# A change to a kernel

A Trainium2 kernel in raw Bass. Each change is traced through the code before it is run; then its result is given, and at the end why.

## The inputs

From the reference program:

~~~python
D_MODEL = 1024
BATCH = 1
SEQ = 1024
DEPTH = 1
DEC_BATCH = 8
DEC_SEQ = 4
PAST_LEN = 4096
PAGE_SIZE = 128
LRU_WIDTH = 768
LRU_BLOCKS = 12
LRU_BLOCK = LRU_WIDTH // LRU_BLOCKS
CONV_W = 4
RG_C = 8.0
SSM_WIDTH = 512
SSM_GROUP = 16
SSM_GROUPS = SSM_WIDTH // SSM_GROUP
SSM_STATE = 64
ATTN_HEADS = 12
HEAD_DIM = 64
ATTN_WIDTH = ATTN_HEADS * HEAD_DIM
DILATED_GROUPS = ((128, 1), (512, 4), (2048, 16))
W_MAX = max(w for w, _ in DILATED_GROUPS)
Q_BLOCK = 128
N_BRANCH = 3
D_FF = 4 * D_MODEL
IN_COLS = LRU_WIDTH + SSM_WIDTH + 3 * ATTN_WIDTH + N_BRANCH * D_MODEL
SPLITS = (LRU_WIDTH, LRU_WIDTH + SSM_WIDTH, LRU_WIDTH + SSM_WIDTH + ATTN_WIDTH,
          LRU_WIDTH + SSM_WIDTH + 2 * ATTN_WIDTH, LRU_WIDTH + SSM_WIDTH + 3 * ATTN_WIDTH)
RMS_EPS = 1e-6
NEG_INF = -1e30
kernel_name = 'hybrid_rglru_s5_dilated_attn_decode_step'
~~~

The reference program's inputs, by name, type and shape:

~~~text
x_prompt: float32 [1, 1024, 1024]
x_sample: float32 [8, 4, 1024]
state_conv: float32 [1, 8, 3, 768]
state_lru: float32 [1, 8, 768]
state_ssm_re: float32 [1, 8, 32, 64]
state_ssm_im: float32 [1, 8, 32, 64]
cache_k: float32 [1, 8, 2048, 12, 64]
cache_v: float32 [1, 8, 2048, 12, 64]
norm_pre_mix: float32 [1, 1024]
norm_post_mix: float32 [1, 1024]
norm_pre_mlp: float32 [1, 1024]
norm_post_mlp: float32 [1, 1024]
w_in: float32 [1, 1024, 6656]
conv_w: float32 [1, 4, 768]
conv_b: float32 [1, 768]
lru_wr: float32 [1, 12, 64, 64]
lru_br: float32 [1, 12, 64]
lru_wi: float32 [1, 12, 64, 64]
lru_bi: float32 [1, 12, 64]
lru_lambda: float32 [1, 768]
ssm_lambda_re: float32 [1, 32, 64]
ssm_lambda_im: float32 [1, 32, 64]
ssm_log_dt: float32 [1, 32]
ssm_b_re: float32 [1, 32, 64, 16]
ssm_b_im: float32 [1, 32, 64, 16]
ssm_c_re: float32 [1, 32, 16, 64]
ssm_c_im: float32 [1, 32, 16, 64]
ssm_d: float32 [1, 32, 16]
glu_w: float32 [1, 512, 1024]
glu_b: float32 [1, 1024]
w_proj_a: float32 [1, 768, 1024]
w_proj_b: float32 [1, 512, 1024]
w_proj_c: float32 [1, 768, 1024]
w_out: float32 [1, 1024, 1024]
mlp_w1: float32 [1, 1024, 4096]
mlp_w2: float32 [1, 4096, 1024]
~~~

## The kernel

This version passes the check below. Parts that the changes do not touch are left out, as marked.

~~~python
from contextlib import ExitStack
import numpy as np
import concourse.bass as bass
from concourse import mybir
F32 = mybir.dt.float32
F32R = mybir.dt.float32r
ALU = mybir.AluOpType
ACT = mybir.ActivationFunctionType
P = 128
D = 1024
KD = D // P
T = 1024
NB, TS = 8, 4
NS = NB * TS
N = T + NS
NBLK, BLK = 3, (T + NS) // 3
LRU, S5W, AW, DFF = 768, 512, 768, 4096
HEADS, HD = 12, 64
HP = HEADS // 2
CW = 4
G, GC, NST = 32, 16, 64
J = G // 2
L = 8
C = T // L
EPS = 1e-6
# ... lines 26 to 35 left out
T_U, T_XA, T_Q, T_K, T_V = S5W // P, LRU // P, HP, HP, HP
# ... lines 37 to 55 left out
T_NAMES = ["11", "t1", "t2", "22", "t3", "21", "t4"]
# ... lines 57 to 62 left out
HALF, QUART = N // 2, N // 4
# ... lines 64 to 68 left out
OUT_BANKS = 6
# ... lines 70 to 114 left out
PER = len(STEP_TILES)
NG = PER * HP
# ... lines 117 to 135 left out
    first = 0
# ... lines 137 to 141 left out
def wait(eng, sem, value):
    if isinstance(value, int) and value <= 0:
        return
    eng.wait_ge(sem, value)
class Steps:
    def __init__(self, eng, sem):
        self.eng, self.sem, self.n, self.base = eng, sem, 0, 0
# ... lines 149 to 167 left out
class Resumed:
    def __init__(self, sem, left):
        self.sem, self.left = sem, left
def past(eng, r, n):
    if n > 0:
        eng.wait_ge(r.sem, r.left + n)
def hybrid_layer(nc, t):
    v, s, pe = nc.vector, nc.scalar, nc.tensor
    with ExitStack() as ctx:
# ... lines 177 to 180 left out
        def own(name, shape, dt=F32):
            return ctx.enter_context(nc.sbuf_tensor(name, shape, dt))
# ... lines 183 to 185 left out
        zeros = own("zeros", [P, KD * P // 2])
        stage = own("stage", [P, 2, N])
        ident = own("ident", [P, P])
        ones = own("ones", [P, P])
# ... lines 190 to 194 left out
        ROW = 4 * N
        AREA = 2 * KD * ROW
# ... lines 197 to 200 left out
        def at(area, off, name, shape, dt=F32):
            start, size = areas[area]
            assert off + 4 * int(np.prod(shape[1:])) <= size, name
            return nc.alloc_sbuf_tensor_at(name, shape, dt, offset=start + off)
        op_hi = at("A", 0, "op_hi", [P, KD, N], F32R)
        op_lo = at("A", AREA // 2, "op_lo", [P, KD, N], F32R)
        hid_hi = at("B", 0, "hid_hi", [P, 2 * FCH, N], F32R)
        hid_lo = at("B", AREA // 2, "hid_lo", [P, 2 * FCH, N], F32R)
        acc = at("R", 0, "acc", [P, KD, N])
        resid = at("A", 0, "resid", [P, KD, N])
        mop_hi, mop_lo = hid_hi, hid_lo
        def weight_slot(off, name):
            return (at("A", off, name + "_hi", [P, KD, P], F32R), at("A", off + KD * P * 4, name + "_lo", [P, KD, P], F32R))
        out_w = [weight_slot(6 * ROW, "ow0"), weight_slot(AREA // 2 + 6 * ROW, "ow1"), (w_hi[:, 0], w_lo[:, 0]), (w_hi[:, 1], w_lo[:, 1]),
                 weight_slot(0, "ow4"), weight_slot(8192, "ow5"), weight_slot(16384, "ow6"), weight_slot(AREA // 2, "ow7")]
        ps = ctx.enter_context(nc.psum_tensor("ps", [P, 8, 512], F32))
        up_w = out_w[0:2]
        early_w = [(at("B", 2 * n * KD * P * 4, f"early{n}_hi", [P, KD, P], F32R),
                    at("B", (2 * n + 1) * KD * P * 4, f"early{n}_lo", [P, KD, P], F32R)) for n in range(2)]
        first_w = [out_w[2], out_w[3]] + up_w
# ... lines 221 to 228 stand in the diff
            return slice(q * BLK, (q + 1) * BLK)
        QB, KH = 4096, FCH * HALF * 4
        def operand_pair(area, off, name):
            return (at(area, off, name + "_hi", [P, FCH, HALF], F32R), at(area, off + KH, name + "_lo", [P, FCH, HALF], F32R))
        up_op = {"11": operand_pair("A", 0, "u11"), "22": operand_pair("A", 4 * ROW, "u22"),
                 "t1": operand_pair("A", 8 * ROW, "ut1"), "t2": operand_pair("A", 12 * ROW, "ut2"),
                 "t3": operand_pair("B", 4 * ROW, "ut3"), "21": operand_pair("B", 8 * ROW, "u21"),
                 "t4": operand_pair("B", 12 * ROW, "ut4")}
# ... lines 237 to 239 left out
        q_b = [{"11": w_raw[:, 0], "22": w_raw[:, 1], "12": quad("B", 0, "q12"), "21": quad("B", QB, "q21"),
                "s1": quad("B", 2 * QB, "q_s1"), "s2": quad("B", 3 * QB, "q_s2")},
               {"11": quad("B", 8 * ROW, "r11"), "21": quad("B", 8 * ROW + QB, "r21"), "22": quad("B", 8 * ROW + 2 * QB, "r22"),
                "s1": quad("B", 8 * ROW + 3 * QB, "r_s1"), "s2": quad("B", 12 * ROW, "r_s2"), "12": quad("B", 12 * ROW + QB, "r12")}]
# ... lines 244 to 275 left out
        h_d = nc.dram_tensor("tmp_h", (NP * len(SUPER), P, FCH * HALF), F32, kind="Internal").ap()
        hp_d = nc.dram_tensor("tmp_hp", (2, P, N), F32, kind="Internal").ap()
# ... lines 278 to 354 left out
        pre_rstd = own("pre_rstd", [P, N])
# ... lines 356 to 370 left out
        bias = at("BR", 12288, "bias", [P, T])
# ... lines 372 to 400 left out
        nbias = at("BR", 73728, "nbias", [P, QUADS, NS])
        mxs = at("BR", 73984, "mxs", [P, 4])
        yos = at("BR", 100000, "yos", [P, HP, NB, TS])
        def banks(x):
            return ps[:, 4 * x:4 * x + 4, 0:QUART]
# ... lines 406 to 411 stand in the diff
            return ap.rearrange("p (b n) -> p b n", b=NBLK)
        def pset(b):
            return ps[:, 3 * b:3 * b + 3, 0:BLK]
        w_loaded = sems("w_loaded", 2)
        w_split = sems("w_split", 2)
# ... lines 417 to 419 left out
        act_own, dve_own = sem("act_own"), sem("dve_own")
# ... lines 421 to 423 left out
        class NormSems:
            def __init__(self, name, tiles):
                self.t = tiles
                self.sq = sem(name + "_sq")
                self.added = sem(name + "_added")
                self.sum = sem(name + "_sum")
                self.rs = sem(name + "_rs")
# ... lines 431 to 435 left out
        n_mix, n_pre, n_ff = (NormSems(x, t_late) for x in ("n_mix", "n_pre", "n_ff"))
# ... lines 437 to 445 left out
        lru_xc, lru_mm, lru_sig, lru_u, lru_sq, lru_h = (
            sem("lru_" + x) for x in ("xc", "mm", "sig", "u", "sq", "h"))
# ... lines 448 to 451 left out
        at_s, at_max, at_p, at_den, at_pn, at_t, at_even, at_odd, at_pv, at_o = (
# ... lines 453 to 468 left out
        x2_done, x2_in, y_done, y_out = (sem(x) for x in ("x2_done", "x2_in", "y_done", "y_out"))
# ... lines 470 to 473 left out
        o_half, out_mm, out_kept = sem("o_half"), sem("out_mm"), sem("out_kept")
        quad_in = [dict(zip(("11", "12", "21", "22"), x)) for x in (
            (Resumed(s0_in, 16), Resumed(bias_in, 16 * RES), Resumed(st_out, 32), Resumed(yos_out, 16)),
            (Resumed(qk_in, 32), Resumed(vn_in, 16), Resumed(tab_in, 128), Resumed(s5_par_in, 64)))]
        xq_in, j_in = Resumed(us_in, 16 * 2 * TS), Resumed(lru_in[0], 80 * (T_XA // 2))
        t_raw_in = [Resumed(x, 16 * (S5_N // 2)) for x in ug_in]
        h_out = Resumed(toep_in[0], 16 * L * (S5_N // 2))
        t_out = [Resumed(toep_in[1], 16 * L * (S5_N // 2)), Resumed(const_in, 64)]
        w_sum, w_high, w_low = Resumed(sa_zero, 1), Resumed(sa_q, 1), Resumed(sa_vt, 1)
        w_low_two = Resumed(sa_norm, ROUNDS)
        entry, kept_act, kept_dve = Resumed(sa_vn, 1), Resumed(us_zero, 1), Resumed(lam_e, 1)
        t_made, x_made = Resumed(lam_a, 1), Resumed(d5p, 1)
        squared, y22_made = Resumed(sa_pt, ROUNDS), Resumed(sa_ot, ROUNDS)
# ... lines 487 to 492 stand in the diff
        def down_banks(u):
            return banks(u).rearrange("p (m z) n -> p m z n", m=2)
        def kept(eng, j, u):
            if j < 0:
                past(eng, kept_dve, K0 - 1 + u)
# ... lines 498 to 518 left out
        def _(sy):
            def weights(i):
                for b in range(2):
                    wait(sy, w_split[b], i)
                    src = t["w"].rearrange("(i b) p k -> i b p k", b=2)
                    src = src[i, b] if isinstance(i, int) else src[bass.ds(i, 1), b].rearrange("a p k -> p (a k)")
                    sy.dma_start(w_raw[:, b], src).then_inc(w_loaded[b], 16)
# ... lines 526 to 528 left out
            def u_store(i):
                for b in range(2):
                    sy.wait_ge(n_in.added, KD + 2 * i + b + 1)
                    for g in range(P // GC):
                        sy.dma_start(by_group(u_rows)[:, :, P // GC * (2 * i + b) + g],
                                     stage[g * GC:(g + 1) * GC, b, 0:T].rearrange("p (t n) -> p t n", t=L)).then_inc(stored[b], 16)
                    sy.dma_start(u_new[(2 * i + b) * P:(2 * i + b + 1) * P], stage[:, b, T:N]).then_inc(stored[b], 16)
# ... lines 536 to 584 left out
            def lru_load(m):
                z = lru_ld[m % 2]
                wait(sy, lru_xc, m)
                wait(sy, lru_h, m - 1)
                for dst, src in ((lru_x[:, CW - 1:], t["keep"][R_XA + m, :, 0:T]),
# ... lines 590 to 593 left out
                    sy.dma_start(dst, src).then_inc(lru_in[m % 2], 16)
# ... lines 595 to 684 left out
            def glu_load(k):
                to = glu_src[k]
# ... lines 687 to 764 left out
            def plain_store(n):
                sy.wait_ge(hid_f, n + 1)
                c, low, k = n // FCH, n % FCH < 2, n // FCH * N + n % 2 * HALF
                for half in range(2):
                    to = hp_d[c][:, n % 2 * HALF:(n % 2 + 1) * HALF] if low and half else h_d[T_NAMES.index(
                        "11" if low else "2" + str(half + 1))][:, k:k + HALF]
                    sy.dma_start(to, stage[:, 1, half * HALF:(half + 1) * HALF]).then_inc(h_out.sem, 16)
            def up_quad(g, name):
                first = up_tile(UPS[g]) + (2 if name[0] == "2" else 0)
                c = (int(name[1]) - 1) * FCH * P
                to = up_source(g, name)
# ... lines 776 to 778 left out
            def down_quad(n, u, name):
                c = (int(name[0]) - 1) * FCH * P + (int(name[1]) - 1) * 2 * P
                to = quads(n, u)[name].rearrange("p (t c k) -> p t c k", t=2, c=2)
# ... lines 782 to 785 left out
            def t_store(g, name):
# ... lines 787 to 791 left out
                src = o_11[g % 2] if name == "11" else o_t[name]
# ... lines 793 to 845 left out
            def job_load(c):
# ... lines 847 to 851 left out
                for name in ("22", "12", "11", "21"):
                    src = hp_d[c] if name == "12" else h_d[T_NAMES.index(name)][:, c * N:(c + 1) * N]
# ... lines 854 to 1038 left out
        def _(act):
# ... lines 1040 to 1112 left out
            def s5_acts(name, c):
                j0, nj = S5_JS[c]
                n = nj * P
                if name == "turn":
                    act.wait_ge(s5_turned, c + 1)
                    s.activation(wtt[:, :, j0:j0 + nj].rearrange("p a j m -> p a (j m)"), ps[:, 6:8, 0:n], ACT.Copy).then_inc(s5_wtt, 1)
# ... lines 1119 to 1136 left out
            def lru_acts(name, m):
# ... lines 1138 to 1142 left out
                elif name == "gate_s":
                    act.wait_ge(lru_mm, 3 * m + 2)
                    s.activation(lru_a[:, T:N], ps[:, 6, 0:NS], ACT.Sigmoid, bias=par[:, 5:6]).then_inc(lru_sig, 1)
                    s.activation(lru_i[:, T:N], ps[:, 6, NS:2 * NS], ACT.Sigmoid, bias=par[:, 6:7]).then_inc(lru_sig, 1)
                    act.wait_ge(lru_sig, 5 * m + 3)
                    s.activation(lru_a[:], lru_a[:], ACT.Tanh, scale=lru_k[:, m:m + 1]).then_inc(lru_sig, 1)
# ... lines 1149 to 1151 left out
                elif name == "root":
                    act.wait_ge(lru_u, m + 1)
                    s.activation(lru_b[:], lru_b[:], ACT.Sqrt).then_inc(lru_sq, 1)
            def sample_acts(name, r):
                if name == "v_turn":
                    act.wait_ge(sa_vt, 1)
                    s.activation(vnew[:].rearrange("p (a h) m -> p a (h m)", a=2), ps[0:NS, 6:8, 0:3 * P], ACT.Copy).then_inc(sa_vn, 1)
                elif name == "exp":
                    act.wait_ge(sa_nb, r + 1)
                    s.activation(sms[:], sms[:], ACT.Exp, bias=mxs[:, 1:2], scale=SCALE, accum_out=mxs[:, 2:3]).then_inc(sa_p, 1)
                elif name == "p_turn":
                    act.wait_ge(sa_t, r + 1)
                    s.activation(pts[:].rearrange("p j m -> p (j m)"), ps[:, 6:8, :].rearrange("p b n -> p (b n)"),
                                 ACT.Copy).then_inc(sa_pt, 1)
# ... lines 1166 to 1179 left out
            act.wait_ge(lru_stored, 16 * T_XA)
# ... lines 1181 to 1187 left out
            def at_copy(g):
# ... lines 1189 to 1191 left out
                s.activation(pt[:, q - 1, 0, 0:n].rearrange("p j m -> p (j m)"), ps[:, 4, 0:n * P], ACT.Copy).then_inc(at_even, 1)
            def at_values(w, k):
                to = vn[:, w % 2, 0:4] if k == 0 else v_far[w % 2][:, 0]
# ... lines 1195 to 1197 left out
                s.activation(to.rearrange("p j m -> p (j m)"), ps[:, 4, :], ACT.Copy).then_inc(at_even, 1)
            def glu_high(k):
# ... lines 1200 to 1202 left out
                s.activation(gop_hi[k][:, T:N].rearrange("p (b t) -> p t b", t=TS),
                             glu_src[k][:, T:N].rearrange("p (t b) -> p t b", t=TS), ACT.Copy).then_inc(op_h, 1)
# ... lines 1205 to 1219 left out
            for n in range(K_B):
                act.wait_ge(mm_ready[0], USES[P_GLU] + n + 1)
                wait(act, glu_y, n)
                s.activation(blocks(prod_t[:, 0]), pset(0), ACT.Sigmoid, bias=glu_b[:, 1, n:n + 1]).then_inc(mm_free[0], 1)
                act.wait_ge(glu_y, n + 1)
                s.activation(op_hi[:, K_B + n], prod_t[:, 1], ACT.Copy).then_inc(glu_h, 1)
            def operand(dst, first, k):
                act.wait_ge(op_in[k % 2], 16 * ((first - K_B) // 2 + k // 2 + 1))
                s.activation(dst[:, k], stage[:, k % 2], ACT.Copy).then_inc(op_h, 1)
# ... lines 1229 to 1233 left out
            def out_high(n):
# ... lines 1235 to 1240 left out
                s.activation(out_w[n][0][:].rearrange("p k m -> p (k m)"), w_raw[:, b], ACT.Copy).then_inc(o_half, 1)
            for k in range(KD):
                if k >= 5:
                    out_high(k - 5)
                if k == KD - 1:
                    out_high(3)
                    for q in range(NBLK):
                        act.wait_ge(merged, 2 * KD + k + q + 1)
                        s.activation(hid_hi[:, k, piece(q)], acc[:, k, piece(q)], ACT.Copy).then_inc(o_hi, 1)
                else:
                    act.wait_ge(merged, 2 * KD + k + 1)
                    s.activation(hid_hi[:, k], acc[:, k], ACT.Copy).then_inc(o_hi, 1)
            for n in range(4, KD):
                out_high(n)
            def up_high(n):
                act.wait_ge(w_loaded[n % 2], 16 * (P_MLP + n // 2 + 1))
                act.wait_ge(out_mm, (NBLK - 1) * KD + n + 1)
                s.activation(first_w[n][0][:].rearrange("p k m -> p (k m)"), w_raw[:, n % 2], ACT.Copy).then_inc(o_half, 1)
            def out_kept_tile(q, pos):
                n, x = OUT_ORDER[q][pos], q * KD + pos
                act.wait_ge(out_mm, x + 1)
                if x in (0, KD - 1):
                    act.wait_ge(o_lo, KD + (NBLK - 1 if x else 0))
                s.activation(acc[:, n, piece(q)], ps[:, x % OUT_BANKS, 0:BLK], ACT.Copy).then_inc(out_kept, 1)
                wait(act, n_mix.added, x - 1)
                s.activation(mix_sq[:, x % 2], ps[:, x % OUT_BANKS, 0:BLK], ACT.Square).then_inc(n_mix.sq, 1)
# ... lines 1267 to 1284 stand in the diff
                    out_kept_tile(q, pos)
                    if q and pos == 1:
# ... lines 1287 to 1303 stand in the diff
                act.wait_ge(mm_ready[b], USES[P_MLP] + 1)
                s.activation(blocks(relu_t[:, b]), pset(b), ACT.Relu).then_inc(hid_r, 1)
                act.wait_ge(hid_r, b + 1)
                act.sem_inc(mm_free[b], 1)
            def unit(n, src):
                act.wait_ge(hid_z, n + 1)
                past(act, h_out, 32 * n)
                s.activation(stage[:, 1], src, ACT.Square).then_inc(hid_f, 1)
            def x_high_part(name, src):
                n = X_OPS.index(name)
                past(act, x_made, {"11": 1, "22": 2, "21": 4, "t3": 5, "t1": 6, "t2": 7, "t4": 8}[name])
                s.activation(up_op[name][0][:].rearrange("p k n -> p (k n)"), xq[src][:].rearrange("p k n -> p (k n)"),
                             ACT.Copy).then_inc(x_high.sem, 1)
            def entry_high(e):
# ... lines 1318 to 1321 left out
                if e < E_DOWN:
                    g, name = e // NP, UP_ORDER[e % NP][0]
                    src = up_source(g, name)
# ... lines 1325 to 1328 left out
                else:
                    n, i, u = (e - E_DOWN) // (2 * NP), (e - E_DOWN) // 2 % NP, e % 2
                    name = DOWN_ORDER[i][0]
                    src = down_source(n, u, name)
# ... lines 1333 to 1337 left out
                s.activation(slot(e)[0].rearrange("p k m -> p (k m)"), src, ACT.Copy).then_inc(w_high.sem, 1)
            def t_high_part(j):
                past(act, t_raw_in[j % 2], 16 * (j // 2 + 1))
                past(act, entry, E_DOWN + 2 * (j - 1) if j >= 2 else E_DOWN - NP + 2 + j)
                s.activation(down_op[j % 2][0][:].rearrange("p k n -> p (k n)"), t_raw[j % 2][:].rearrange("p k n -> p (k n)"),
                             ACT.Copy).then_inc(t_high.sem, 1)
            def keep(g, name, x):
# ... lines 1345 to 1349 left out
                s.activation(four(o_11[g % 2] if name == "11" else o_t[name]), banks(x), ACT.Copy).then_inc(kept_act.sem, 1)
            def square(g, name):
                x = o_11[g % 2] if name == "11" else o_t[name]
                if name == "22":
                    past(act, y22_made, g + 1)
                else:
                    past(act, kept_dve, 5 * g + {"12": 3, "11": 4, "21": 5}[name])
                step(s.activation(x, x, ACT.Relu))
# ... lines 1358 to 1366 stand in the diff
            for n in range(2):
                unit(n, relu_t[:, n])
            x_high_part("11", "11")
            act.wait_ge(hid_f, 2)
            x_high_part("22", "22")
            unit(2, stage[:, 0])
            x_high_part("t1", "12")
            unit(3, stage[:, 0])
            act.wait_ge(mm_ready[1], USES[P_MLP] + 2)
            x_high_part("t2", "11")
            unit(4, stage[:, 0])
            unit(5, stage[:, 0])
# ... lines 1379 to 1388 left out
            for e in range(E_ALL):
# ... lines 1390 to 1394 left out
                if e >= E_DOWN:
                    j, u = (e - E_DOWN) // 2, e % 2
                    if j < NP or j == 3 * NP:
# ... lines 1398 to 1406 left out
                        s.activation(in_pieces(sums[j % NP], u), down_banks(u), ACT.Copy).then_inc(kept_act.sem, 1)
# ... lines 1408 to 1419 left out
            def odd_square(q):
                past(act, kept_dve, LAST_KEPT)
                if q:
                    act.wait_ge(n_ff.added, odd_summed(q - 1))
                s.activation(odd_sq, odd_rows(q), ACT.Square).then_inc(n_ff.sq, 1)
            def even_square(q, first, last):
                act.wait_ge(last_kept, sums_done(q, last - 1))
                s.activation(even_sq[first // 2][:, first % 2:first % 2 + last - first], even_rows(q, first, last),
                             ACT.Square).then_inc(n_ff.sq, 1)
            def last_root(q):
                act.wait_ge(n_ff.sum, q + 1)
                wait(act, n_ff.h, q)
                s.activation(ff_rs, total_ps[q % 2], ACT.Sqrt, bias=EPS, scale=1.0 / D).then_inc(n_ff.rs, 1)
# ... lines 1433 to 1448 left out
        def _(dve):
# ... lines 1450 to 1454 left out
            def add_square(n, k):
                dve.wait_ge(n.sq, k + 1)
                wait(dve, n.added, k)
                if k == 0:
                    v.tensor_copy(n.t.sum[:], n.t.sq[:, 0]).then_inc(n.added, 1)
                else:
                    v.tensor_tensor(n.t.sum[:], n.t.sum[:], n.t.sq[:, k % 2], ALU.add).then_inc(n.added, 1)
# ... lines 1462 to 1482 left out
            for n, x in enumerate(IN_PIECES):
                dve.wait_ge(n_in.rs, n + 1)
                step(v.reciprocal(t_in.rstd[:, x], t_in.rs[:, x]))
            def scale_u(i):
                for b in range(2):
# ... lines 1488 to 1491 left out
                    v.tensor_tensor(new, new, t_in.rstd[:, T:N].rearrange("p (b t) -> p t b", t=TS), ALU.mult).then_inc(n_in.added, 1)
# ... lines 1493 to 1628 left out
            sq = half_t[:, 0, 0:2 * J * NB].rearrange("p (a j b) -> p a j b", a=2, j=J)
# ... lines 1630 to 1765 left out
            dve.wait_ge(lru_stored, 16 * T_XA)
# ... lines 1767 to 1781 left out
            def at_denominators(g):
# ... lines 1783 to 1785 left out
                v.reciprocal(got[:, 2, 0:n], got[:, 1, 0:n]).then_inc(at_den, 1)
# ... lines 1787 to 1791 left out
            def at_values(w, k):
                to = vn[:, w % 2, 4:8] if k == 1 else v_far[w % 2][0:HD, 1]
# ... lines 1794 to 1796 left out
                v.tensor_copy(to.rearrange("p j m -> p (j m)"), ps[0:to.shape[0], 5, :]).then_inc(at_odd, 1)
# ... lines 1798 to 1846 left out
            def low_part(dst_hi, dst_lo, first, k):
                dve.wait_ge(op_h, first + k + 1)
                v.tensor_tensor(dst_lo[:, k], stage[:, k % 2], dst_hi[:, k].bitcast(F32), ALU.subtract).then_inc(op_l, 1)
# ... lines 1850 to 1881 left out
            def last_mult(q):
                v.tensor_tensor(prod_t[:, 1, piece(q)], ps[:, 3 + q, 0:BLK], gate_t[:, 1, piece(q)], ALU.mult).then_inc(c_last, 1)
            def last_add(q):
                dve.wait_ge(c_last, q + 1)
                v.tensor_tensor(acc[:, KD - 1, piece(q)], acc[:, KD - 1, piece(q)], prod_t[:, 1, piece(q)], ALU.add).then_inc(merged, 1)
# ... lines 1887 to 1899 left out
            dve.wait_ge(c_last, NBLK)
# ... lines 1901 to 1904 left out
            def mix_square(q, pos):
                x = q * KD + pos
                dve.wait_ge(n_mix.sq, x + 1)
                wait(dve, n_mix.added, x)
                if pos == 0:
                    wait(dve, n_mix.sum, q)
# ... lines 1911 to 1926 stand in the diff
                x = q * KD + k
                dve.wait_ge(n_pre.hi, x + 1)
                v.scalar_tensor_tensor(out=mop_lo[:, k, piece(q)], in0=res_p[:, k], scalar=gains[:, 2, k:k + 1],
                                       in1=mop_hi[:, k, piece(q)].bitcast(F32), op0=ALU.mult,
                                       op1=ALU.subtract).then_inc(n_pre.lo, 1)
            def add_pre(q, k):
                x = q * KD + k
                dve.wait_ge(n_pre.sq, x + 1)
                wait(dve, n_pre.added, x)
                if k == 0:
                    wait(dve, n_pre.sum, q)
                    v.tensor_copy(pre_sum, pre_sq[x % 2]).then_inc(n_pre.added, 1)
                else:
# ... lines 1940 to 1947 stand in the diff
                    mlp_low(q, k - 1)
                    if q < NBLK - 1:
                        add_pre(q, k - 1)
            for q in range(NBLK):
                for pos in range(KD):
                    mix_square(q, pos)
                    if q and pos == 1:
# ... lines 1955 to 1974 stand in the diff
                got = pset(b) if tile < FCH else ps[:, 4 * b:4 * b + 3, 0:BLK]
                v.scalar_tensor_tensor(out=blocks(stage[:, 0]), in0=got, scalar=0.0, in1=blocks(pre_rstd[:]),
                                       op0=ALU.max, op1=ALU.mult).then_inc(hid_z, 1)
                dve.wait_ge(hid_z, tile + 1)
                dve.sem_inc(mm_free[b], 1)
            for k in range(KD):
                dve.wait_ge(x2_out[k], 16 * NBLK)
            for n in range(2):
                dve.wait_ge(hid_r, n + 1)
                v.tensor_tensor(relu_t[:, n], relu_t[:, n], pre_rstd[:], ALU.mult).then_inc(hid_z, 1)
# ... lines 1985 to 1992 left out
            def x_sum(to, a, b, op, seen):
                past(dve, x_made, seen)
                v.tensor_tensor(flat(xq[to]), flat(xq[a]), flat(xq[b]), op).then_inc(x_made.sem, 1)
            def x_low_part(name, src):
                past(dve, x_high, X_OPS.index(name) + 1)
                hi, lo = up_op[name]
                v.tensor_tensor(flat(lo), flat(xq[src]), flat(hi).bitcast(F32), ALU.subtract).then_inc(x_low.sem, 1)
# ... lines 2000 to 2026 left out
            def ps_add(e, g, to, other):
                past(dve, entry, e + 1)
                past(dve, kept_act, 2 * g + 2)
                v.tensor_tensor(four(to), four(other), banks(e % 2), ALU.add).then_inc(kept_dve.sem, 1)
                past(dve, kept_dve, 5 * g + e % NP - 1)
            def t_part(n, to, a, b, op):
                v.tensor_tensor(to, a, b, op).then_inc(t_made.sem, 1)
# ... lines 2034 to 2092 left out
            def combine(n, to, a):
                past(dve, combined, n)
                v.tensor_tensor(flat(sums[to]), flat(sums[to]), flat(sums[a]), ALU.add).then_inc(combined.sem, 1)
# ... lines 2096 to 2117 left out
            def last_sum(q, first, last):
                dve.wait_ge(last_mm, 4 * q + last)
                past(dve, kept_dve, LAST_KEPT)
                past(dve, combined, len(COMBINE))
                to = even_rows(q, first, last)
                v.tensor_tensor(to, to, ps[:, first:last, 0:LAST_B], ALU.add).then_inc(last_kept, 1)
            def odd_sum(q):
                dve.wait_ge(n_ff.sq, odd_squared(q))
                v.tensor_tensor(odd_sq[:, 0:2], odd_sq[:, 0:2], odd_sq[:, 2:4], ALU.add).then_inc(n_ff.added, 1)
                dve.wait_ge(n_ff.added, odd_summed(q) - 1)
                v.tensor_tensor(pre_rstd[:, last_piece(q)], odd_sq[:, 0], odd_sq[:, 1], ALU.add).then_inc(n_ff.added, 1)
            def even_sum(q):
                dve.wait_ge(n_ff.sq, even_squared(q, 3))
                v.tensor_tensor(even_sq[0], even_sq[0], even_sq[1], ALU.add).then_inc(n_ff.added, 1)
# ... lines 2132 to 2136 left out
            def last_row(q, k):
                n = rows_added(q, k)
                src = last_acc(q, k)
                dve.wait_ge(last_kept, sums_done(q, 3))
                if own_row(q, k):
                    dve.wait_ge(x2_in, 16 * KD)
                    to, y = own_ps, res_rows[k][:, last_piece(q)]
# ... lines 2144 to 2179 left out
        def _(te):
# ... lines 2181 to 2481 left out
            te.wait_ge(at_max, 2 * MEMBERS[NG])
            te.wait_ge(at_even, copied(P_GRAN[NG - 1][0]))
            te.wait_ge(at_odd, copied(P_GRAN[NG - 1][1]))
# ... lines 2485 to 2508 left out
            def out_tile(q, pos):
                n, x = OUT_ORDER[q][pos], q * KD + pos
                te.wait_ge(w_split[n % 2], P_OUT + n // 2 + 1)
                if x < OUT_BANKS:
                    te.wait_ge(mm_free[x // 3], USES[P_OUT])
                else:
                    te.wait_ge(out_kept, x - OUT_BANKS + 1)
# ... lines 2516 to 2521 stand in the diff
                        te.wait_ge(o_lo, KD + q)
                    for part, (w, y) in enumerate(((hi, hid_hi), (hi, hid_lo), (lo, hid_hi))):
                        mm = pe.matmul(ps[:, x % OUT_BANKS, 0:BLK], w[:, k], y[:, k, piece(q)],
                                       start=(k == 0 and part == 0), stop=(k == KD - 1 and part == 2))
                mm.then_inc(out_mm, 1)
# ... lines 2527 to 2537 stand in the diff
                    if q and pos == 1:
# ... lines 2539 to 2544 stand in the diff
                                   start=(k == 0 and part == 0), stop=(k == KD - 1 and part == 2))
# ... lines 2546 to 2562 stand in the diff
                te.wait_ge(n_pre.lo, KD * (NBLK - 1) + k + 1)
                for b in range(2):
                    mm = first_up(b, k, NBLK - 1)
                    if k == KD - 1:
                        mm.then_inc(mm_ready[b], 1)
            for b in range(2):
                te.wait_ge(w_split[b], P_MLP + 2)
                te.wait_ge(mm_free[b], USES[P_MLP] + 1)
                hi, lo = up_w[b]
                for k in range(KD):
                    for part, (w, y) in enumerate(((hi, mop_hi), (hi, mop_lo), (lo, mop_hi))):
# ... lines 2574 to 2582 stand in the diff
                te.wait_ge(mm_free[b], USES[P_MLP] + i)
                if n == FCH + 1:
                    te.wait_ge(n_pre.h, NBLK)
                for k in range(KD):
                    for part, (w, y) in enumerate(((w_hi, mop_hi), (w_hi, mop_lo), (w_lo, mop_hi))):
                        for q in range(NBLK):
                            mm = pe.matmul(ps[:, 4 * b + q, 0:BLK], w[:, b, k], y[:, k, piece(q)],
# ... lines 2590 to 2593 left out
            def total_part(q, src, first=False, last=False):
                return pe.matmul(total_ps[q % 2], ones[:], src, start=first, stop=last)
            def last_total(q):
                te.wait_ge(n_ff.added, even_summed(q))
                wait(te, n_ff.rs, q - 1)
                total_part(q, pre_rstd[:, last_piece(q)], first=True)
                total_part(q, even_sq[0][:, 0])
                total_part(q, even_sq[0][:, 1], last=True).then_inc(n_ff.sum, 1)
            def end_total():
                q = LAST_P - 1
                te.wait_ge(n_ff.sq, even_squared(q, 1))
                total_part(q, even_sq[0][:, 0])
                total_part(q, even_sq[0][:, 1])
                te.wait_ge(n_ff.sq, even_squared(q, 2))
                total_part(q, even_sq[1][:, 0])
                te.wait_ge(n_ff.sq, even_squared(q, 3))
                total_part(q, even_sq[1][:, 1], last=True).then_inc(n_ff.sum, 1)
# ... lines 2611 to 2644 left out
            for n in range(len(SUPER)):
                for i in range(NP):
                    j = NP * n + i
                    past(te, t_low, j + 1)
                    if n == len(SUPER) - 1 and i >= NP - 2:
                        for z in range(2):
                            q = 2 * (i - NP + 2) + z
                            for u in range(2):
                                past(te, w_low_two, 2 * j + u + 1)
                                for m in range(2):
                                    last_tile(E_DOWN + 2 * j + u, down_op[j % 2], q, 2 * u + m)
                                    if q and (u, m) == (1, 0):
                                        last_total(q - 1)
                                        if q == LAST_P - 1:
                                            te.wait_ge(n_ff.added, odd_summed(q))
                                            wait(te, n_ff.rs, q - 1)
# ... lines 2661 to 2679 left out
def kernel(**inputs):
# ... lines 2681 to 2725 left out
    arrays = dict(
        w=stream.reshape(-1, P, KD * P),
        x=np.concatenate([_features(a["x_prompt"]), _features(a["x_sample"])], axis=2),
        ident=np.eye(P, dtype=np.float32), ones=np.ones((P, P), np.float32),
# ... lines 2730 to 2741 left out
        bias=_log_count(T - P + np.arange(P)[:, None] - np.arange(T)[None, :]),
# ... lines 2743 to 2777 left out
~~~

## The check

Each version is built for the chip and then run in the instruction-level simulator with its race detector on. The run must end, and the outputs must be finite and agree with the reference within bounds. A version can fail by a data race, a semaphore race, a deadlock, NaN or inf, wrong values, a read of memory that it has not written, or a refusal by the build. The simulator fills memory that was never written with NaN and refuses most reads of bytes that still belong to an earlier tile.

## Change 1, to the kernel above

~~~diff
--- before.py
+++ after.py
@@ -221,8 +221,11 @@
         res_p = at("A", AREA // 2 + 2 * ROW, "res_p", [P, KD, BLK])
         mix_sq = at("A", AREA // 2 + 2 * ROW + 4 * KD * BLK, "mix_sq", [P, 2, BLK])
         mix_sum = at("A", AREA // 2 + 2 * ROW + 4 * (KD + 2) * BLK, "mix_sum", [P, BLK])
-        pre_rs = at("A", AREA // 2 + 2 * ROW + 4 * (KD + 3) * BLK, "pre_rs", [P, BLK])
-        mix_rs, mix_rstd, mix_tmp = (stage[:, 0, n * BLK:(n + 1) * BLK] for n in range(3))
+        TOK, TCH = BLK // 4, 4
+        norm_small = own("norm_small", [P, 4, TCH])
+        mix_rs, mix_inv, pre_rs, pre_inv = (norm_small[0:TOK, n] for n in range(4))
+        pre_diag, mix_diag = (stage[0:TOK, 0, n * BLK:(n + 1) * BLK].rearrange("p (c n) -> p c n", c=TCH) for n in range(2))
+        mix_tmp = stage[:, 0, 2 * BLK:3 * BLK]
         pre_sq, pre_sum = [stage[:, 1, n * BLK:(n + 1) * BLK] for n in range(2)], stage[:, 1, 2 * BLK:]
         relu_t = at("A", 4 * ROW, "relu_t", [P, 2, N])
         def piece(q):
@@ -406,6 +409,9 @@
         def four(ap):
             return ap.rearrange("p (b n) -> p b n", b=4)
         o_11 = [stage[:, 0], pre_rstd[:]]
+        mix_tot, pre_tot = (ps[0:TOK, n, 400:400 + TCH] for n in (6, 7))
+        mix_rstd = [ps[:, n, 0:BLK] for n in (6, 6, 7)]
+        pre_spread = [ps[:, n, 0:BLK] for n in (7, 6, 6)]
         rstd_ps, own_ps = (ps[:, n, 0:LAST_B] for n in (7, 4))
         total_ps = [ps[:, n, 0:LAST_B] for n in (5, 6)]
         def blocks(ap):
@@ -487,6 +493,8 @@
         x_high, x_low = Resumed(d5, 2), Resumed(a5, 4)
         t_high, t_low = Resumed(sa_nb, ROUNDS), Resumed(sa_p, ROUNDS)
         rows_dead, combined = Resumed(sa_masked, ROUNDS), Resumed(sa_t, ROUNDS)
+        mix_out, pre_out, pre_inverted = Resumed(lru_xc, T_XA), Resumed(lru_u, T_XA), Resumed(lru_sq, T_XA)
+        pre_part = Resumed(at_den, NG)
         JOB = len(UPS)
         def in_pieces(x, u):
             return x[:, 2 * u:2 * u + 2].rearrange("p m (z n) -> p m z n", z=2)
@@ -1267,18 +1275,24 @@
             def mix_root(q):
                 act.wait_ge(n_mix.sum, q + 1)
                 wait(act, n_mix.h, q)
-                s.activation(mix_rs, ps[:, 6, 0:BLK], ACT.Sqrt, bias=EPS, scale=1.0 / D).then_inc(n_mix.rs, 1)
+                s.activation(mix_rs, mix_tot, ACT.Sqrt, bias=EPS, scale=1.0 / D).then_inc(n_mix.rs, 1)
             def pre_root(q):
                 act.wait_ge(n_pre.sum, q + 1)
-                wait(act, n_pre.h, q)
-                s.activation(pre_rs[:], ps[:, 7, 0:BLK], ACT.Sqrt, bias=EPS, scale=1.0 / D).then_inc(n_pre.rs, 1)
+                past(act, pre_inverted, q)
+                s.activation(pre_rs, pre_tot, ACT.Sqrt, bias=EPS, scale=1.0 / D).then_inc(n_pre.rs, 1)
+            def pre_copy(q):
+                past(act, pre_out, q + 1)
+                s.activation(pre_rstd[:, piece(q)], pre_spread[q], ACT.Copy).then_inc(n_pre.h, 1)
             def mlp_high(q, k):
                 act.wait_ge(x2_done, q * KD + k + 1)
                 s.activation(mop_hi[:, k, piece(q)], res_p[:, k], ACT.Copy, scale=gains[:, 2, k:k + 1]).then_inc(n_pre.hi, 1)
             def pre_square(q, k):
                 x = q * KD + k
                 act.wait_ge(x2_done, x + 1)
-                wait(act, n_pre.added, x - 1)
+                if q < NBLK - 1 or k < 2:
+                    wait(act, n_pre.added, x - 1)
+                else:
+                    past(act, pre_part, k - 1)
                 s.activation(pre_sq[x % 2], res_p[:, k], ACT.Square).then_inc(n_pre.sq, 1)
             for q in range(NBLK):
                 for pos in range(KD):
@@ -1287,17 +1301,19 @@
                         mix_root(q - 1)
                     if q:
                         for k in AFTER[q][pos]:
+                            if (q, pos, k) == (2, KD - 1, 6):
+                                mix_root(2)
                             mlp_high(q - 1, k)
                             pre_square(q - 1, k)
                     if q == 2 and pos == 3:
                         pre_root(0)
+                    if q == 2 and pos == 6:
+                        pre_copy(0)
                     if q == 2 and pos in UP_HIGH:
                         up_high(UP_HIGH.index(pos))
-            mix_root(2)
             for k in range(KD):
-                if k == 2:
-                    pre_root(1)
                 mlp_high(2, k)
+            pre_root(1)
             for k in range(2):
                 pre_square(2, k)
             def first_relu(b):
@@ -1358,9 +1374,11 @@
                 s.activation(x, x, ACT.Square).then_inc(squared.sem, 1)
             for b in range(2):
                 first_relu(b)
+            pre_copy(1)
             for k in range(2, KD):
                 pre_square(2, k)
             pre_root(2)
+            pre_copy(2)
             for k in range(KD):
                 act.wait_ge(x2_out[k], 16 * NBLK)
             act.wait_ge(n_pre.lo, KD * NBLK)
@@ -1911,16 +1929,22 @@
                     v.tensor_copy(mix_sum[:], mix_sq[:, x % 2]).then_inc(n_mix.added, 1)
                 else:
                     v.tensor_tensor(mix_sum[:], mix_sum[:], mix_sq[:, x % 2], ALU.add).then_inc(n_mix.added, 1)
+            def diagonal(to, inv):
+                return v.tensor_tensor(to, ident[0:TOK, 0:TOK].unsqueeze(1).broadcast_to([TOK, TCH, TOK]),
+                                       inv.unsqueeze(2).broadcast_to([TOK, TCH, TOK]), ALU.mult)
             def mix_inverse(q):
                 dve.wait_ge(n_mix.rs, q + 1)
-                v.reciprocal(mix_rstd, mix_rs).then_inc(n_mix.h, 1)
-                dve.wait_ge(n_mix.h, q + 1)
-                dve.wait_ge(out_kept, KD * (q + 1))
+                step(v.reciprocal(mix_inv, mix_rs))
+                past(dve, mix_out, q)
+                diagonal(mix_diag, mix_inv).then_inc(n_mix.h, 1)
             def add_mixed(q, k):
                 x = q * KD + k
                 dve.wait_ge(x_in[k], 16 * (q + 2))
+                if k == 0:
+                    past(dve, mix_out, q + 1)
+                    dve.wait_ge(out_kept, KD * (q + 1))
                 step(v.scalar_tensor_tensor(out=mix_tmp, in0=acc[:, k, piece(q)], scalar=gains[:, 1, k:k + 1],
-                                            in1=mix_rstd, op0=ALU.mult, op1=ALU.mult))
+                                            in1=mix_rstd[q], op0=ALU.mult, op1=ALU.mult))
                 v.tensor_tensor(res_p[:, k], res_p[:, k], mix_tmp, ALU.add).then_inc(x2_done, 1)
                 dve.wait_ge(x2_done, x + 1)
             def mlp_low(q, k):
@@ -1940,8 +1964,9 @@
                     v.tensor_tensor(pre_sum, pre_sum, pre_sq[x % 2], ALU.add).then_inc(n_pre.added, 1)
             def pre_inverse(q):
                 dve.wait_ge(n_pre.rs, q + 1)
-                v.reciprocal(pre_rstd[:, piece(q)], pre_rs[:]).then_inc(n_pre.h, 1)
-                dve.wait_ge(n_pre.h, q + 1)
+                step(v.reciprocal(pre_inv, pre_rs))
+                past(dve, pre_out, q)
+                diagonal(pre_diag, pre_inv).then_inc(pre_inverted.sem, 1)
             def mixed(q, k):
                 add_mixed(q, k)
                 if k:
@@ -1955,20 +1980,20 @@
                         mix_inverse(q - 1)
                     if q:
                         for k in AFTER[q][pos]:
+                            if (q, pos, k) == (2, KD - 1, 6):
+                                mix_inverse(2)
                             mixed(q - 1, k)
+                    if (q, pos) == (2, 4):
+                        pre_inverse(0)
                 if q:
                     mlp_low(q - 1, KD - 1)
                     add_pre(q - 1, KD - 1)
-            pre_inverse(0)
-            mix_inverse(2)
             for k in range(KD):
                 mixed(2, k)
             mlp_low(2, KD - 1)
             pre_inverse(1)
-            for k in range(KD):
-                add_pre(2, k)
-            for q in range(2, NBLK):
-                pre_inverse(q)
+            pre_inverse(2)
+            dve.wait_ge(n_pre.h, NBLK)
             def scaled(tile, b, uses):
                 dve.wait_ge(mm_ready[b], uses + 1)
                 wait(dve, hid_f, tile)
@@ -2516,6 +2541,8 @@
                     te.wait_ge(n_mix.sq, x - OUT_BANKS + 1)
                 hi, lo = out_w[n]
                 for k in range(KD):
+                    if q and (pos, k) == (2, 4):
+                        mix_spread(q - 1)
                     if x == 0:
                         te.wait_ge(o_lo, k + 1)
                     elif pos == 0 and k == KD - 1:
@@ -2527,11 +2554,38 @@
             def mix_total(q):
                 te.wait_ge(n_mix.added, KD * (q + 1))
                 wait(te, n_mix.rs, q)
-                pe.matmul(ps[:, 6, 0:BLK], ones[:], mix_sum[:], start=True, stop=True).then_inc(n_mix.sum, 1)
+                for c in range(TCH):
+                    mm = token_sum(mix_tot, mix_sum[:], c)
+                mm.then_inc(n_mix.sum, 1)
+            def token_sum(to, src, c, first=True, last=True):
+                return pe.matmul(to[:, c:c + 1], src[:, TOK * c:TOK * (c + 1)], ones[:, 0:1], start=first, stop=last)
+            def mix_spread(q):
+                te.wait_ge(n_mix.h, q + 1)
+                if q < NBLK - 1:
+                    wait(te, x2_done, KD * q)
+                else:
+                    te.wait_ge(n_pre.h, 1)
+                pe.matmul(mix_rstd[q].rearrange("p (c n) -> p c n", c=TCH), ones[0:TOK, :], mix_diag, start=True, stop=True).then_inc(mix_out.sem, 1)
             def pre_total(q):
                 te.wait_ge(n_pre.added, KD * (q + 1))
                 wait(te, n_pre.rs, q)
-                pe.matmul(ps[:, 7, 0:BLK], ones[:], pre_sum, start=True, stop=True).then_inc(n_pre.sum, 1)
+                for c in range(TCH):
+                    mm = token_sum(pre_tot, pre_sum, c)
+                mm.then_inc(n_pre.sum, 1)
+            def pre_total_part(k):
+                te.wait_ge(n_pre.sq, KD * (NBLK - 1) + k + 1)
+                if k == 0:
+                    te.wait_ge(n_pre.rs, NBLK - 1)
+                    pe.matmul(pre_tot, zeros[:, 0:TOK], zeros[:, 0:TCH], start=True, stop=False)
+                for c in range(TCH):
+                    mm = token_sum(pre_tot, pre_sq[k % 2], c, False, k == KD - 1 and c == TCH - 1)
+                mm.then_inc(n_pre.sum if k == KD - 1 else pre_part.sem, 1)
+            def pre_spread_out(q):
+                past(te, pre_inverted, q + 1)
+                if q:
+                    te.wait_ge(x2_done, KD * (NBLK - 1))
+                    te.wait_ge(n_pre.h, q)
+                pe.matmul(pre_spread[q].rearrange("p (c n) -> p c n", c=TCH), ones[0:TOK, :], pre_diag, start=True, stop=True).then_inc(pre_out.sem, 1)
             for q in range(NBLK):
                 for pos in range(KD):
                     out_tile(q, pos)
@@ -2539,6 +2593,8 @@
                         mix_total(q - 1)
                     if q == 2 and pos == 2:
                         pre_total(0)
+                    if q == 2 and pos == 5:
+                        pre_spread_out(0)
             def first_up(b, k, q):
                 for part, (w, y) in enumerate(((w_hi, mop_hi), (w_hi, mop_lo), (w_lo, mop_hi))):
                     mm = pe.matmul(ps[:, 3 * b + q, 0:BLK], w[:, b, k], y[:, k, piece(q)],
@@ -2546,17 +2602,23 @@
                 return mm
             for b in range(2):
                 te.wait_ge(w_split[b], P_MLP + 1)
-            for q in range(NBLK - 1):
-                te.wait_ge(n_pre.lo, KD * (q + 1))
+            te.wait_ge(n_pre.lo, KD)
+            for b in range(2):
+                te.wait_ge(n_mix.sq, (NBLK * KD - OUT_BANKS) + 3 * b + 1)
+                te.wait_ge(out_kept, (NBLK * KD - OUT_BANKS) + 3 * b + 1)
+                for k in range(KD):
+                    first_up(b, k, 0)
+                    if (b, k) == (0, KD - 1):
+                        mix_total(2)
+            te.wait_ge(n_mix.sq, NBLK * KD - 1)
+            te.wait_ge(out_kept, NBLK * KD - 1)
+            for k in range(KD):
+                te.wait_ge(n_pre.lo, KD + k + 1)
                 for b in range(2):
-                    te.wait_ge(n_mix.sq, (NBLK * KD - OUT_BANKS) + 3 * b + q + 1)
-                    te.wait_ge(out_kept, (NBLK * KD - OUT_BANKS) + 3 * b + q + 1)
-                    for k in range(KD):
-                        first_up(b, k, q)
-                        if (q, b, k) == (0, 0, KD - 1):
-                            mix_total(2)
-                if q == 0:
-                    pre_total(1)
+                    first_up(b, k, 1)
+                if k == 1:
+                    mix_spread(2)
+            pre_total(1)
             te.wait_ge(n_mix.sq, NBLK * KD)
             te.wait_ge(out_kept, NBLK * KD)
             for k in range(KD):
@@ -2574,9 +2636,14 @@
                         for q in range(NBLK):
                             mm = pe.matmul(ps[:, 3 * b + q, 0:BLK], w[:, k], y[:, k, piece(q)],
                                            start=(k == 0 and part == 0), stop=(k == KD - 1 and part == 2))
+                    if b == 0 and k == 1:
+                        pre_spread_out(1)
+                    if b == 0 and 1 <= k <= 4:
+                        pre_total_part(2 * k - 2)
+                        pre_total_part(2 * k - 1)
+                    if b == 0 and k == 6:
+                        pre_spread_out(2)
                 mm.then_inc(mm_ready[b], 1)
-                if b == 0:
-                    pre_total(2)
             for n in range(FCH, STD):
                 b, i = n % 2, n // 2
                 te.wait_ge(w_split[b], P_MLP + i + 1)
~~~

### Trace

1. Hunks in order, with N = 1056, BLK = 352, TOK = 88, TCH = 4.
 - SBUF: `norm_small` [128,4,4] is new, 64 bytes per partition. `pre_diag`, `mix_diag` and `mix_tmp` take columns 0..351, 352..703 and 704..1055 of `stage[:, 0]`.
 - PSUM: `mix_tot` is bank 6 and `pre_tot` bank 7, columns 400..403. `mix_rstd` is banks 6, 6, 7 and `pre_spread` banks 7, 6, 6, columns 0..351.
 - Semaphores: `mix_out`, `pre_out`, `pre_inverted` and `pre_part` resume `lru_xc`, `lru_u`, `lru_sq` and `at_den`.
 - ACT: roots work on 88x4 values, `pre_copy` is new and increments `n_pre.h`, `mix_root(2)` moves, and the `pre_square` waits change.
 - DVE: `diagonal` is added, the `out_kept` wait moves to `add_mixed`, the order changes, and the `add_pre(2, k)` calls go.
 - PE: `token_sum`, `mix_spread`, `pre_total_part` and `pre_spread_out` are added, and `first_up` is reordered.

2. Is the arithmetic right? `token_sum` gives `to[n, c]` = the sum over partitions of `src[:, 88c + n]`. The diagonal holds inv[n, c] at (n, c, n). Contracting 88 rows with ones gives inv[n, c] on all 128 partitions at column 88c + n, which is the original layout. The output of 352 fp32 fits one bank.

3. Are operands legal? The `scalar_tensor_tensor` in `add_mixed` reads `acc` and the gain from SBUF and one tensor, `mix_rstd[q]`, from PSUM. PE writes fp32, and ACT reads PSUM into SBUF. GpSimd is not involved. `norm_small` rows 0..87 are written by Sqrt and reciprocal before they are read.

4. Do the accumulation bits survive? `pre_total_part(0)` first writes zeros over all four columns with `start=True, stop=False`. All 32 later one-column matmuls use start False. `pre_spread_out(1)` clears bank 6 bits only, while this group sits in bank 7. No bank-7 start falls between parts 0 and 7. That `zeros` still holds zero rests on lines left out.

5. Are the diagonals and small tiles safe? `mix_inverse(q)` has `past(dve, mix_out, q)` before overwriting `mix_diag`, so spread q-1 has read it. `mix_root(q)` waits for `n_mix.h` q, hence the previous reciprocal and diagonal are complete. The pre side mirrors this with `pre_out` and `pre_inverted`. Before `scaled` reuses `stage[:, 0]`, DVE has `dve.wait_ge(n_pre.h, NBLK)`, and `pre_copy(2)` waits for `pre_out` 3.

6. Does the q = 1 phase run? `mix_total(0)` follows tile (1,1), ACT roots, DVE inverts, and PE at (pos 2, k 4) waits for `n_mix.h` 1. All are reachable. For q = 2, `mix_spread(1)` needs `x2_done` 8, produced by `mixed(0, ...)` in DVE's q = 1 pass.
 `pre_total(0)` at (2,2) feeds `pre_root(0)` at pos 3, `pre_inverse(0)` at pos 4, `pre_spread_out(0)` at pos 5 and `pre_copy(0)` at pos 6. No cycle appears.

7. Does the q = 2 tail run? `mix_total(2)` needs `n_mix.added` 24, which comes from `mix_square(2, 7)` before that position's mixed calls. ACT then passes `mix_root(2)` before `mlp_high(1, 6)`, and DVE passes `mix_inverse(2)`. PE reaches `mix_spread(2)` after k = 1, needing `n_pre.lo` 10 and `n_pre.h` 1, both available.
 Later `pre_square(2, 2)` needs `pre_part` 1 from part 0. `pre_square(2, 7)` needs 6 from part 5. Part 7 gives `n_pre.sum` 3. `pre_spread_out(2)` needs `pre_inverted` 3 and `n_pre.h` 2. This chain finishes too.

8. Are the pre squares protected? x = 16 and 17 wait for `n_pre.added` 15 and 16, so the older squares have been added. Parity x % 2 equals k % 2 for q = 2. No printed line waits for `n_pre.added` 24. Hidden users, and the final counts of the resumed semaphores, cannot be settled.

9. Which banks do later matmuls meet? The second group's `pset(1)` stops at bank 5. Tile FCH+1 has b = 1 and writes banks 4..6 after `te.wait_ge(n_pre.h, NBLK)`, so ACT has read `pre_spread[2]` from bank 6.

10. Now bank sharing between totals and live spreads. After `mix_spread(2)` fills bank 7, DVE runs `mixed(2, 0)` to `mixed(2, 7)`, each reading `in1=mix_rstd[q]` from bank 7, all partitions. PE goes on through `first_up` k = 2..7, then `pre_total(1)`, which writes `ps[0:88, 7, 400:404]`.
 Its waits are `n_pre.added` 16 and `n_pre.rs` 1. The 16th addition is `add_pre(1, 7)`, which DVE runs before `mixed(2, 0)`. The last `first_up` wait, `n_pre.lo` 16, is from `mlp_low(1, 7)`, also before it. So no wait in front of this PE write follows any of the eight DVE reads.

11. Could another line order it? `pre_root(1)` comes after `mlp_high(2, 7)`, so ACT's read is behind `x2_done` 24, but it is a consumer of `pre_total(1)` and does not hold it back. `pre_total_part(0)` is safe through `n_pre.rs` 2. `first_up(b, k, 2)` waits come after `pre_total(1)` in PE's queue. Nothing closes the gap.

12. Do disjoint columns rescue it? No: the Trainium skill's PSUM page says that PE writing and VectorE reading one bank in one 32-partition quadrant collide even at disjoint columns, so guarding must be by bank. Quadrants 0 to 2 are shared here. The overlap is likely in time: PE has 36 matmuls left after the spread, while DVE has eight rounds of several dependent operations.

13. Is there a second such place? `mix_total(1)` writes bank 6 at (2,1) after `n_mix.added` 16. DVE signals that in `mix_square(1, 7)`, ahead of the mixed calls in `AFTER[1][7]`, which read `mix_rstd[0]` in bank 6. `AFTER` is not printed, so this one is only possible. By contrast `mix_spread(1)` carries `x2_done` 8, and `pre_spread_out(1)` carries `x2_done` 16.

14. Weighing: the arithmetic, byte lifetimes and wait chains close on the printed lines. The fault met first is `pre_total(1)` writing bank 7 while DVE reads `mix_rstd[2]` there, unordered on every schedule. The remaining doubt is whether the detector counts disjoint columns of one bank. The forecast is a data race in the form of a PSUM bank conflict.

Verdict before the run: it fails with a data race (chance of passing: 39 in 100).

### Result

The version failed with a data race.

~~~text
PsumBankConflict: PSUM bank conflict (core 0): PE WRITE(ps) and the earlier DVE READ(ps) both use PSUM bank 6, partitions 0-31, and nothing orders them: the earlier instruction is DVE instruction #1126 and engine PE is only synchronized with DVE instructions through #1125.
Prior Instruction I-6504 : DVE TensorScalarPtr wait:S[x_in7]>=32 out=[dt.float32@stage_set+704:[[2112, 128], [1, 352]]] in=[dt.float32@acc_53_set+7392:[[8448, 128], [1, 352]], dt.float32@gains_set+15:[[32, 128], [1, 1]], dt.float32@ps_set+3072:[[4096, 128], [1, 352]]] op0=AluOpType.mult reverse0=False op1=AluOpType.mult reverse1=False apply_transpose=False is_tensor_scalar_addr=False is_scalar_tensor_tensor=True is_tensor_tensor_scan=False negate_second_output=False  update:S[dve_own]++1
Current Instruction I-15803 :  PE Matmult wait:S[n_mix_rs]>=1 out=[dt.float32@ps_set+3472:[[4096, 88], [1, 1]]] in=[dt.float32@ones_set:[[128, 128], [1, 1]], dt.float32@mix_sum_73_set:[[352, 128], [1, 88]]] start_tensor_calc=True stop_tensor_calc=True tile_size=(128, 128) tile_position=(0, 0) 
~~~

## Trying a fix

Step 13 found it: the current PE matmul is `mix_total(1)` (`n_mix_rs` >= 1); the prior DVE read, I-6504, is `add_mixed(0, 7)`. PE needs `x2_done` 8, and 14 for `mix_total(2)`, since 16 would deadlock behind `mix_inverse(2)`. Step 10's `pre_total(1)` moves behind `n_pre.lo` 24.

~~~diff
--- before.py
+++ after.py
@@ -2555,4 +2555,5 @@
                 te.wait_ge(n_mix.added, KD * (q + 1))
                 wait(te, n_mix.rs, q)
+                wait(te, x2_done, (0, KD, KD + 6)[q])
                 for c in range(TCH):
                     mm = token_sum(mix_tot, mix_sum[:], c)
@@ -2619,9 +2620,10 @@
                 if k == 1:
                     mix_spread(2)
-            pre_total(1)
             te.wait_ge(n_mix.sq, NBLK * KD)
             te.wait_ge(out_kept, NBLK * KD)
             for k in range(KD):
                 te.wait_ge(n_pre.lo, KD * (NBLK - 1) + k + 1)
+                if k == KD - 1:
+                    pre_total(1)
                 for b in range(2):
                     mm = first_up(b, k, NBLK - 1)
~~~

Each total now follows the DVE reads issued before it in its bank. `mixed(1, 6)` and `mixed(1, 7)` follow `mix_inverse(2)`, so they come after `mix_total(2)` and its root. `n_pre.lo` 24 needs neither `pre_root(1)` nor `pre_inverse(1)`, so the move closes no cycle on the printed lines. The remaining risks are `AFTER`, left-out load waits, the contents of `zeros` and the final counts of resumed semaphores. A pass is more likely than not. Chance of passing: 77 in 100.

The patched version passed the check.

The run confirms the patched order; no chip ran it. The patch cures the fault. No run tested alone the 14 in `mix_total(2)` or the `pre_total(1)` move. Whether the 14 is needed rests on whether `AFTER[2][7]` holds a k below 6. The move gives up running that total while `mixed(2, k)` reads bank 7, an overlap the bank rule forbids. The `x2_done` wait in `mix_spread` is now redundant for q = 1.

## Why change 1 failed

`mix_total(1)` waited only for `n_mix.added` 16 and `n_mix.rs` 1. The 16th addition belongs to `mix_square(1, 7)`, which gives no order after the later bank reads. Before the change `mix_rstd` lay in `stage`; ACT's root was bank 6's only printed reader in this phase, covered by `wait(te, n_mix.rs, q)`.

The rule is in the Trainium skill's PSUM page. On a chip an overlap in time raises the error and mostly corrupts the read; no chip run shows it.

The trace in hindsight. The forecast was right. Step 12's bank rule decided it. The reported pair is the one in step 13, left there as "only possible" because `AFTER` is not printed; the message settles it. Step 14 is false in "The fault met first is `pre_total(1)`": `mix_total(1)` stands earlier in PE's queue, after tile (2,1). Step 10's bank 7 pair, never reported by a run, does follow from the printed lines; step 12's 36 matmuls recount as 6*2*3. In the patched version `pre_total(1)` stands behind `n_pre.lo` 24, which DVE gives after its last bank 7 read. The doubt about disjoint columns is settled: the checker counts them. Steps 4 and 8 rested partly on left-out lines.

To carry over. When a value that another engine reads moves from SBUF into a PSUM bank, check every access by another engine to that bank in the same 32-partition quadrants, small totals in other columns included. Each must be ordered either after or before each read, as `mix_total(2)` is after `mixed(1, 5)` and before `mixed(1, 6)`. A guard on the next large write alone comes too late.
